# A change to a kernel

A Trainium2 kernel in raw Bass. Each change is traced through the code before it is run; then its result is given, and at the end why.

## The inputs

From the reference program:

~~~python
D_MODEL = 1024
BATCH = 1
SEQ = 512
DEPTH = 2
HEAD_DIM = 64
A_WIDTH = D_MODEL // 2
A_HEADS = A_WIDTH // HEAD_DIM
CHUNK = 128
B_WIDTH = D_MODEL // 2
CONV_WIDTH = 31
IN_WIDTH = 2 * A_WIDTH + 2 * B_WIDTH
ATTN_HEADS = D_MODEL // HEAD_DIM
DILATED_PATTERNS = ((128, 1), (512, 4), (2048, 16))
BLOCK = 128
ROPE_THETA = 10000.0
D_FF = 2816
FFN_CONV_WIDTH = 3
EPS = 1e-6
NEG = -1e30
NSA_Q_HEADS = 6
NSA_KV_HEADS = 2
NSA_HPG = NSA_Q_HEADS // NSA_KV_HEADS
NSA_WIDTH = NSA_Q_HEADS * HEAD_DIM
N_BRANCH = 3
NSA_KV_COLS = N_BRANCH * 2 * NSA_KV_HEADS * HEAD_DIM
CMP_BLOCK = 32
CMP_STRIDE = 16
CMP_HIDDEN = 64
SEL_BLOCK = 64
SEL_TOP_N = 16
WINDOW = 512
FORCE_SCORE = 1.0e4
GLA_HEADS = 6
GLA_DK = 32
GLA_DV = 64
GLA_WIDTH = GLA_HEADS * GLA_DV
GLA_GATE_RANK = 16
GLA_GATE_NORM = 16.0
GLA_CHUNK = 64
POOL_WINDOWS = (2, 4, 8, 16)
POOL_GROUPS = 4
POOL_GROUP = 64
POOL_WIDTH = POOL_GROUPS * POOL_GROUP
MIX_WIDTH = NSA_WIDTH + GLA_WIDTH + POOL_WIDTH
D_FF_2 = 4 * D_MODEL
def setup_inputs(seed=0):
    out = dict(first_inputs(seed))
    for name, value in second_inputs(seed + 1).items():
        if name != "x":
            out[name + "_2"] = value
    return out
def setup_inputs(seed=0):
    import zlib
    import numpy as np
    out = dict(_drawn_inputs(seed))
    spreads = {}
    factors = {'even_norm_g': 2.928,
     'even_b_in': 2.966,
     'even_v_ln_g': 8.0,
     'even_v_ln_b': 8.0,
     'even_b_s': 5.792,
     'even_conv_ln_g': 4.707,
     'even_conv_ln_b': 5.315,
     'odd_norm_g': 8.0,
     'ffn_norm_g': 2.909,
     'ffn_conv_b': 2.888,
     'cmp_pos_2': 22.687,
     'gla_b_gate_2': 8.0,
     'gla_norm_g_2': 23.32,
     'pool_scale_2': 22.406,
     'cmp_w1_2': 2.687}
    for name, (base, spread) in spreads.items():
        noise = np.random.default_rng([zlib.crc32(name.encode()), seed]).standard_normal(out[name].shape)
        drawn = base * np.exp(spread * noise) if base else spread * noise
        out[name] = jnp.asarray(drawn.astype(out[name].dtype))
    for name, factor in factors.items():
        out[name] = (out[name] * factor).astype(out[name].dtype)
    return out
~~~

## The kernel

This version passes the check below. Parts that the changes do not touch are left out, as marked.

~~~python
from contextlib import ExitStack
import numpy as np
import concourse.bass as bass
from concourse import mybir
F32 = mybir.dt.float32
F32R = mybir.dt.float32r
I32 = mybir.dt.int32
ALU = mybir.AluOpType
ACT = mybir.ActivationFunctionType
AX = mybir.AxisListType
P = 128
T = 512
TT = T // P
# ... lines 14 to 17 left out
HC = HALF // P
TAPS = 31
# ... lines 20 to 32 left out
GLA_CHUNK = 64
GLA_CHUNKS = T // GLA_CHUNK
DEPTH2 = 2
# ... lines 36 to 38 left out
ALPHA = float((2 * DEPTH2) ** 0.25)
# ... lines 40 to 44 left out
RANK = 16
# ... lines 46 to 48 left out
GATE_ROW = 32
# ... lines 50 to 67 left out
for _l in range(DEPTH2):
    VECS += [(f"gla_norm_g{_l}", 3), (f"pool_scale{_l}", 2), (f"ln1_g{_l}", DC), (f"ln1_b{_l}", DC),
             (f"ln2_g{_l}", DC), (f"ln2_b{_l}", DC)]
VEC_AT = {}
VEC_COLS = 0
for _n, _w in VECS:
    VEC_AT[_n] = VEC_COLS
    VEC_COLS += _w
VEC_EVEN = VEC_AT["odd_norm_g"]
TABLES = [("identity", P), ("ones", P), ("eps", 2), ("swap2", P), ("cumulate", P), ("head_mean", P),
          ("dilated", T), ("causal", T), ("cos", T), ("sin", T), ("cos2", T), ("sin2", T),
          ("cmp_mask", TT * N_CMP), ("inv_count", 2 * POOL_PAD),
          ("inv_window", 2), ("bias_row", 1), ("gla_mask", P)]
TAB_AT = {}
TAB_COLS = 0
for _n, _w in TABLES:
    TAB_AT[_n] = (TAB_COLS, _w)
    TAB_COLS += _w
TAB_EVEN = TAB_AT["swap2"][0]
# ... lines 87 to 92 left out
FIRST = 5
ADD = {n: 2 * HC + (FIRST + 1) * i for i, n in enumerate(f"ln{a}_{l}" for l in range(DEPTH2) for a in (1, 2))}
ORDER = (2, 3, 4, 5, 6, 7, 0, 1)
CENT = {n: 2 * HC + DC * i for i, n in enumerate(ADD)}
PART = {n: 1 + 2 * i for i, n in enumerate(ADD)}
NORM, _at = {}, 0
for _i, (_n, _w) in enumerate([("even", DC), ("v", HC), ("conv", HC), ("f0", DC), ("odd", DC), ("f1", DC), ("final", DC)]
# ... lines 100 to 105 stand in the diff
    _at += _w
H_FILL = {n: DC * i for i, n in enumerate(
    ["even", "even_out", "f0", "odd", "f1"] + [f"{a}{l}" for l in range(DEPTH2) for a in ("in", "out", "up")])}
XR = {n: DC * i for i, n in enumerate(
    ["f0", "odd", "f1", "final"] + [f"{a}{l}" for l in range(DEPTH2) for a in ("ln1_", "half", "ln2_")])}
def z_bank(s):
    return (s + (s >= Z_OG)) % 2
def make_tables():
    t = {}
    i = np.arange(P)
    t["identity"] = np.eye(P)
    t["ones"] = np.ones((P, P))
    t["eps"] = np.tile([EPS, LN_EPS], (P, 1))
    swap2 = np.zeros((P, P))
    half, half2 = HD // 2, 8
    for base in (0, HD):
        for d in range(half2):
            swap2[base + half2 + d, base + d] = -1.0
            swap2[base + d, base + half2 + d] = 1.0
    t["swap2"] = swap2
    pos = np.arange(T, dtype=np.float32)
    inv = (np.float32(10000.0) ** (-np.arange(half, dtype=np.float32) / np.float32(half))).astype(np.float32)
# ... lines 128 to 130 left out
    inv2 = (np.float32(500000.0) ** (-np.arange(half2, dtype=np.float32) * np.float32(2.0) / np.float32(16))).astype(np.float32)
    ang2 = (pos[None, :] * inv2[:, None]).astype(np.float32)
    cos2, sin2 = np.ones((HD, T)), np.zeros((HD, T))
# ... lines 134 to 136 left out
    same = (i[:, None] // GLA_CHUNK) == (i[None, :] // GLA_CHUNK)
    t["cumulate"] = same & (i[:, None] <= i[None, :])
    t["gla_mask"] = same & (i[:, None] <= i[None, :])
    t["head_mean"] = ((i[:, None] // HD) == (i[None, :] // HD)) / HD
    dist = P * (3 - np.arange(T)[None, :] // P) + i[:, None] - np.arange(T)[None, :] % P
# ... lines 142 to 145 left out
    token = P * np.arange(TT)[None, :, None] + i[:, None, None]
    last = CMP_STRIDE * np.arange(N_CMP)[None, None, :] + CMP_BLOCK - 1
    t["cmp_mask"] = np.where(last <= token, 0.0, BIG).reshape(P, TT * N_CMP)
    count, window = np.zeros((P, 2, POOL_PAD)), np.zeros((P, 2))
    for g, w in enumerate((2, 4, 8, 16)):
        rows = slice(HD * (g % 2), HD * (g % 2) + HD)
        count[rows, g // 2, :] = 1.0 / np.minimum(np.arange(POOL_PAD) + 1, w)
# ... lines 153 to 155 left out
    return np.concatenate([np.asarray(t[n], np.float32).reshape(P, w) for n, w in TABLES], axis=1)
def program(nc, wstream, xt, vecs, tables, spatial_w, spatial_b, gate_w, pool_w, cmp_w1, cmp_w2, cmp_p, out):
    with ExitStack() as ctx:
        def sb(name, shape, dt=F32, scope=ctx):
            return scope.enter_context(nc.sbuf_tensor(name, shape, dt))
        def sem(name):
            return ctx.enter_context(nc.semaphore(name))
        PS = ctx.enter_context(nc.psum_tensor("PS", [P, 8, T], F32))
        TAB = sb("TAB", [P, TAB_COLS])
        sb("FILL", [P, TAB_FILL])
        X = sb("X", [P, DC, T])
# ... lines 167 to 172 left out
        RSTD = sb("RSTD", [P, T])
        STD = sb("STD", [P, T])
        VEC = sb("VEC", [P, VEC_COLS])
        WARM = sb("WARM", [P, len(NORM)])
        def vec(name, j=0):
            return VEC[:, VEC_AT[name] + j:VEC_AT[name] + j + 1]
        def tab(name):
            at, w = TAB_AT[name]
            return TAB[:, at:at + w]
        with ExitStack() as even:
            NB = sb("NB", [P, DC, T], scope=even)
            CB = sb("CB", [P, HC, PAD + T], scope=even)
# ... lines 185 to 187 left out
            V = sb("V", [P, HC, T], scope=even)
# ... lines 189 to 194 left out
            RSTDV = sb("RSTDV", [P, T], scope=even)
        TAPD = Y[:].rearrange("p a b -> p (a b)")[:, 0:TAPS * P].rearrange("p (k m) -> p k m", m=P)
        with ExitStack() as ffn:
            sb("FILLF", [P, SCOPE_FILL], scope=ffn)
            NBF = sb("NBF", [P, DC, T], scope=ffn)
# ... lines 200 to 205 left out
        with ExitStack() as odd:
# ... lines 207 to 219 left out
            PB = sb("PB", [P, 2, 1280], scope=odd)
# ... lines 221 to 224 left out
        with ExitStack() as mixer:
# ... lines 226 to 251 left out
            PU = sb("PU", [P, 2, POOL_PAD + T], scope=mixer)
# ... lines 253 to 270 left out
        def keys_high(b, e, rows=slice(0, P)):
# ... lines 272 to 277 left out
        with ExitStack() as ffn2:
            sb("FILL2", [P, SCOPE_FILL], scope=ffn2)
            NB2 = sb("NB2", [P, DC, T], scope=ffn2)
# ... lines 281 to 293 left out
        y_done = sem("y_done")
        x_ready = sem("x_ready")
        h_hi = sem("h_hi")
        h_lo = sem("h_lo")
        n_sq = sem("n_sq")
        n_part = sem("n_part")
        n_sum = sem("n_sum")
# ... lines 301 to 306 stand in the diff
        e_z = sem("e_z")
        e_sig = sem("e_sig")
        e_glu = sem("e_glu")
        e_gelu = sem("e_gelu")
        e_conv = sem("e_conv")
        e_diag = sem("e_diag")
        e_conv3 = sem("e_conv3")
# ... lines 314 to 402 left out
        ROW_AT = {3: 0, 2: 512, 0: 896, 1: 1024}
# ... lines 404 to 409 left out
        def _(sp):
            def load_x(n):
                w = DC // X_PARTS
                sp.dma_start(X[:, n * w:(n + 1) * w, :], xt[:, n * w:(n + 1) * w, :]).then_inc(x_loaded[n], 16)
# ... lines 414 to 428 left out
            for n in range(DC):
                sp.wait_ge(x_new, DC * (2 * DEPTH2 - 1) + n + 1)
                sp.dma_start(out[:, n, :], X[:, n, :]).then_inc(out_stored, 16)
            sp.wait_ge(out_stored, 16 * DC)
        @block.gpsimd
        def _(pool):
# ... lines 435 to 439 left out
            for l in range(DEPTH2):
                pool.wait_ge(tile_done, L_IN[l])
                for dst, src in ((GW, gate_w), (PW, pool_w), (W2, cmp_w2), (CP, cmp_p), (W1, cmp_w1)):
                    pool.dma_start(dst[:], src[l]).then_inc(m_loaded, 16)
                pool.memset(PU[:, :, 0:POOL_PAD], 0.0)
                pool.memset(AT[:], 0.0).then_inc(m_zero, 1)
                for n in range(2):
# ... lines 447 to 449 left out
                    src, width = PU[:, n, :], 1
                    for dst in (PA, PD) if n == 0 else (PA, PD, PA, PD):
                        first = 2 * width - 1
                        pool.tensor_tensor(dst[:, first:], src[:, first:], src[:, first - width:POOL_PAD + T - width], ALU.add)
                        pool.drain()
                        src, width = dst, 2 * width
                    for half, win in ((0, PA), (1, PD)):
                        rows = slice(half * HD, (half + 1) * HD)
                        early = tab("inv_count")[rows, n * POOL_PAD:(n + 1) * POOL_PAD]
                        pool.tensor_tensor(win[rows, 0:POOL_PAD], win[rows, POOL_PAD:2 * POOL_PAD], early, ALU.mult)
                        pool.drain()
                        pool.tensor_scalar(win[rows, 2 * POOL_PAD:], win[rows, 2 * POOL_PAD:],
                                           tab("inv_window")[rows, n:n + 1], None, ALU.mult)
# ... lines 463 to 470 left out
        def _(act):
            def split_hi(i, c, first=False):
                b = c % 2
                act.wait_ge(w_loaded[b], 16 * (i + c // 2 + 1))
                if not first:
                    act.wait_ge(tile_done, 2 * i + c - 1)
                act.activation(WH[:, b, :], RAW[:, b, :], ACT.Copy).then_inc(w_hi, 1)
            def squares(buf, src, order, ready, base):
                for q, n in enumerate(order):
                    act.wait_ge(ready, base + q + 1)
                    act.activation(buf[:, n, :], src[:, n, :], ACT.Square).then_inc(n_sq, 1)
            def bring_root(nm):
                n = NORM[nm][1]
                act.activation(WARM[:, n:n + 1], tab("ones")[:, 0:1], ACT.Sqrt)
            def root(nm, bank, width):
# ... lines 486 to 492 stand in the diff
                    act.activation(HH[:, n, :], buf[:, n, :], ACT.Copy).then_inc(h_hi, 1)
            def fill_scaled(buf, gain, waits):
                for n in range(DC):
                    act.wait_ge(*waits[n])
                    act.activation(HH[:, n, :], X[:, n, :], ACT.Identity, scale=vec(gain, n)).then_inc(h_hi, 1)
                    act.activation(buf[:, n, :], X[:, n, :], ACT.Square).then_inc(n_sq, 1)
            def new_x(nm):
                return [(x_ready, XR[nm] + n + 1) for n in range(DC)]
            split_hi(0, 0, first=True)
            act.wait_ge(c_loaded, 32)
            bring_root("even")
            fill_scaled(NB, "even_norm_g", [(x_loaded[n * X_PARTS // DC], 16) for n in range(DC)])
            split_hi(0, 1, first=True)
            root("even", 2, D)
            for j in range(HC):
# ... lines 508 to 512 left out
                act.activation(SIG[:], ZE[:, 1, :], ACT.Sigmoid, bias=vec("even_b_in", 12 + j)).then_inc(e_sig, 1)
            def gelu(s):
                j = s - 2 * HC
                act.wait_ge(e_z, s + 1)
                dst = V[:, j, :] if j < HC else U[:, j - HC, :]
                act.activation(dst, ZE[:, s % 2, :], ACT.Gelu_apprx_tanh,
                               bias=vec("even_b_in", 4 + j if j < HC else j - HC)).then_inc(e_gelu, 1)
# ... lines 520 to 522 left out
            for j in range(HC):
# ... lines 524 to 526 left out
                for k in range(*DIAG_PARTS[j:j + 2]):
                    ins = act.activation(TAPD[:, k, :], tab("identity"), ACT.Identity,
                                         scale=vec("even_conv_w", (HC - 1) * TAPS + k))
                ins.then_inc(e_diag, 1)
            squares(NB, V, range(HC), n_cent, 0)
# ... lines 532 to 535 left out
            for n in range(HC):
                act.wait_ge(n_row, ROWS["v"] + n + 1)
                act.activation(V[:, n, :], NB[:, n, :], ACT.Identity, scale=vec("even_v_ln_g", n),
                               bias=vec("even_v_ln_b", n)).then_inc(e_vaff, 1)
# ... lines 540 to 548 left out
            act.activation(CONV[:, HC - 1, :], PS[:, 7, :], ACT.Identity, bias=vec("even_conv_b", HC - 1)).then_inc(e_kept3, 1)
            gelu(15)
            squares(NB, CONV, range(HC), n_cent, HC)
# ... lines 552 to 557 left out
            for n in range(HC):
                if n % 2 == 0:
                    split_hi(0, E_OUT + 2 + n // 2)
                act.wait_ge(n_row, ROWS["conv"] + n + 1)
                act.activation(Y[:, HC + n, :], NB[:, n, :], ACT.Silu, scale=vec("even_conv_ln_g", n),
                               bias=vec("even_conv_ln_b", n))
# ... lines 564 to 568 left out
            def conv_ffn(l):
# ... lines 570 to 575 left out
                def last_tap(i, b, first=False):
# ... lines 577 to 580 left out
                    act.activation(ACCS[:, b, :], ZF[:, b, :], ACT.Identity, scale=w[:, 2:3], bias=w[:, 3:4]).then_inc(f_acc, 1)
# ... lines 582 to 606 left out
            def exps(u, PB=PB, NEGMAX=NEGMAX, SUM=SUM):
                for q, i in enumerate(ROW_ORDER):
                    for e in range(2):
                        w = (i + 1) * P
                        act.wait_ge(at_max, 8 * u + 2 * q + e + 1)
                        row = PB[:, e, ROW_AT[i]:ROW_AT[i] + w]
                        act.activation(row, row, ACT.Exp, scale=-1.0, bias=NEGMAX[:, 4 * e + i:4 * e + i + 1],
                                       accum_out=SUM[:, 4 * e + i:4 * e + i + 1]).then_inc(at_exp, 1)
            def keep_pt(u, PT=PT):
                for e in range(2):
                    for part, cols in enumerate((slice(0, T), slice(T, 1280))):
                        act.wait_ge(at_pt, 4 * u + 2 * e + part + 1)
                        act.activation(PT[:, e, cols], head_banks(e)[:, cols], ACT.Copy).then_inc(at_ptc, 1)
# ... lines 620 to 688 left out
            def layer_norm(nm, fill):
# ... lines 690 to 692 left out
                bias = nm.replace("_", "_b")
                for n in range(DC):
                    act.wait_ge(n_row, ROWS[nm] + n + 1)
                    if fill is not None:
                        act.activation(HH[:, n, :], NB2[:, n, :], ACT.Identity, bias=vec(bias, n)).then_inc(h_hi, 1)
                    act.activation(X[:, n, :], NB2[:, n, :], ACT.Identity, bias=vec(bias, n)).then_inc(x_new, 1)
            def mix_layer(l):
# ... lines 700 to 734 left out
                def gate_logs():
# ... lines 736 to 741 left out
                    act.activation(LS[:], LS[:], ACT.Ln, bias=1.0).then_inc(g_soft, 1)
# ... lines 743 to 756 left out
                def inverse():
                    act.wait_ge(g_q, l + 1)
                    act.activation(GA[:], BC[:], ACT.Exp, scale=-1.0).then_inc(g_inv, 1)
# ... lines 760 to 770 left out
                def cmp_exp(jj):
                    act.wait_ge(c_sm, 2 * (NSA_PAIRS * l + jj) + 2)
                    act.activation(PC[:], PC[:], ACT.Exp, scale=-1.0).then_inc(c_x, 1)
# ... lines 774 to 795 left out
                def gla_root(n):
                    act.wait_ge(g_ms, 3 * l + n + 1)
                    act.wait_ge(g_ki, l + 1)
                    act.activation(SD[n], PS[:, 4, :], ACT.Sqrt, bias=tab("eps")[:, 0:1]).then_inc(g_sd, 1)
# ... lines 800 to 905 left out
            def square_ffn(l):
                for half in range(2):
# ... lines 908 to 916 left out
                    last = l == DEPTH2 - 1 and half == 1
# ... lines 918 to 920 left out
            for l in range(DEPTH2):
# ... lines 922 to 924 left out
                layer_norm(f"ln2_{l}", None if l == DEPTH2 - 1 else H_FILL[f"in{l + 1}"])
        @block.tensor
        def _(pe):
            def project(i, c, bank=None):
                b = c % 2
                bank = b if bank is None else bank
                pe.wait_ge(w_lo, 2 * i + c + 1)
                for k in range(DC):
                    w = slice(k * P, (k + 1) * P)
                    pe.matmul(PS[:, bank, :], WH[:, b, w], HH[:, k, :], start=(k == 0), stop=False)
                    pe.matmul(PS[:, bank, :], WH[:, b, w], HL[:, k, :], start=False, stop=False)
                    last = pe.matmul(PS[:, bank, :], WL[:, b, w], HH[:, k, :], start=False, stop=(k == DC - 1))
                    if k == DC - 1:
                        last.then_inc(tile_done, 1)
            def add_rows(i, c, rh, rl, first, final, frees=None, order=ORDER):
                b = c % 2
                pe.wait_ge(w_lo, 2 * i + c + 1)
                for n in order if first else range(DC):
                    if frees and n in frees:
                        pe.wait_ge(*frees[n])
                    w = slice(n * P, (n + 1) * P)
                    pe.matmul(PS[:, n, :], WH[:, b, w], rh, start=first, stop=False)
                    pe.matmul(PS[:, n, :], WH[:, b, w], rl, start=False, stop=False)
                    last = pe.matmul(PS[:, n, :], WL[:, b, w], rh, start=False, stop=final)
                    if final and n != DC - 1:
                        last.then_inc(y_done, 1)
                last.then_inc(tile_done, 1)
            def sum_rows(buf, bank, waits, done, part=None):
                for q, (n, *wait) in enumerate(waits):
                    pe.wait_ge(*wait)
                    pe.matmul(PS[:, bank, :], tab("ones"), buf[:, n, :], start=(q == 0),
                              stop=(part is None and q == len(waits) - 1)).then_inc(done, 1)
                if part:
                    pe.wait_ge(*part)
                    pe.matmul(PS[:, bank, :], tab("ones"), MU[:], start=False, stop=True).then_inc(done, 1)
            def sum_squares(buf, n, bank, nm, final, ready=None):
                pe.wait_ge(*(ready or (n_sq, NORM[nm][0] + n + 1)))
# ... lines 962 to 967 stand in the diff
                for step in range(DC + behind):
                    for b in range(tiles):
                        k = step - b * behind
                        if not 0 <= k < DC:
                            continue
                        w = slice(k * P, (k + 1) * P)
# ... lines 974 to 979 left out
                    if buf and step >= behind:
                        sum_squares(buf, step - behind, 2, nm, step == DC + 1)
            pe.wait_ge(c_loaded, 32)
            first_tiles(0, H_FILL["even"], 1, NB, "even")
# ... lines 984 to 993 left out
                    last = pe.matmul(PS[:, 7, :], TAPD[:, k, :], CB[:, HC - 1, k:k + T], start=(k == 0), stop=(k == TAPS - 1))
                    if k == TAPS - 1:
                        last.then_inc(e_conv3, 1)
            for s in range(1, 12):
                tile(s)
            taps(0)
# ... lines 1000 to 1006 stand in the diff
            for t in range(TT):
                for n in range(HC):
                    pe.wait_ge(e_vaff, n + 1)
                    last = pe.transpose(PS[:, 2 + t, n * P:(n + 1) * P], V[:, n, t * P:(t + 1) * P], tab("identity"))
                last.then_inc(e_vt, 1)
            taps(2)
# ... lines 1013 to 1023 left out
            for n in range(HC):
                sum_squares(NB, n, 7, "conv", n == HC - 1)
            frees = {n: (e_y, n - 1) for n in (3, 4, 5)} | {7: (n_std, NORM["conv"][1] + 1), 0: (e_z, 16)}
# ... lines 1027 to 1030 left out
            def conv_ffn(l):
                base = F_UP[l] // 2
                first_tiles(base, H_FILL[f"f{l}"], 1, NBF, f"f{l}")
# ... lines 1034 to 1054 left out
            def scores(short, full, frees):
                for i in ROW_ORDER:
                    w = (i + 1) * P
                    for e in range(2):
                        bank = 2 + 3 * e + ROW_AT[i] // T
                        if i and bank in frees:
                            pe.wait_ge(*frees[bank])
                        short(head_banks(e)[:, ROW_AT[i]:ROW_AT[i] + w], e, slice(i * P, w), slice(0, w), i > 0)
                for i in ROW_ORDER:
                    w = (i + 1) * P
                    for e in range(2):
                        last = full(head_banks(e)[:, ROW_AT[i]:ROW_AT[i] + w], e, slice(i * P, w), slice(0, w), i != 2)
# ... lines 1067 to 1087 left out
            def turn_v(j):
                pe.wait_ge(o_v, j + 1)
                for t in range(TT):
                    last = pe.transpose(PS[:, 4 + 3 * (t // 2), T // 2 + (t % 2) * P:T // 2 + (t % 2 + 1) * P],
                                        VRAW[:, t * P:(t + 1) * P], tab("identity"))
                last.then_inc(o_turn, 1)
            def pair_scores(j):
                def short(out, e, qs, ks, start):
                    own = slice(e * HD, (e + 1) * HD)
# ... lines 1097 to 1134 left out
            for t in range(TT):
                last = pe.transpose(PS[:, 0, t * P:(t + 1) * P], VRAW[:, t * P:(t + 1) * P], tab("identity"))
            last.then_inc(o_turn, 1)
            pe.wait_ge(o_vt, PAIRS)
            values(PAIRS - 1, VT)
            for k in range(DC):
                pe.wait_ge(o_lo, k + 1)
                if k == 0:
                    pe.wait_ge(o_lo, DC)
                add_rows(0, O_OUT + k, OH[:, k, :], OL[:, k, :], k == 0, k == DC - 1)
# ... lines 1145 to 1157 stand in the diff
                    if s == Z_OG:
                        kept(s - 1)
                    elif s == Z_OG + 1:
                        pe.wait_ge(v_kept, 2 * l + 2)
                    elif s >= 2:
                        kept(s - 2)
# ... lines 1164 to 1168 left out
                def gate_logits():
                    kept(Z_GATE)
                    for t in range(TT):
                        last = pe.transpose(PS[:, 6, t * P:(t + 1) * P], ZT[:, Z_GATE, t * P:(t + 1) * P], tab("identity"))
# ... lines 1173 to 1178 left out
                def cumulate():
                    pe.wait_ge(g_ls, l + 1)
                    for a in range(2):
                        for t in range(TT):
                            last = pe.matmul(PS[0:GK, 4 + a, t * P:(t + 1) * P], LS[:, t, a * GK:(a + 1) * GK], tab("cumulate"),
                                             start=True, stop=True)
                    last.then_inc(g_cum, 1)
                def swap(q):
# ... lines 1187 to 1189 left out
                    pe.matmul(PS[:, SWAPS[q][1], :], tab("swap2"), ZT[:, SWAPS[q][0], :], start=True, stop=True)\
                      .then_inc(r_swap, 1)
                def hidden(kv):
                    pe.wait_ge(c_tb, 2 * l + kv + 1)
                    for t in range(CMP_BLOCK):
                        for g in range(2):
                            rows = slice(g * HD, (g + 1) * HD)
# ... lines 1197 to 1199 left out
                def turn_values(b):
                    kept((Z_VS, Z_VW)[b])
                    for t in range(TT):
                        last = pe.transpose(PS[:, (3, 1)[b], t * P:(t + 1) * P], ZT[:, (Z_VS, Z_VW)[b], t * P:(t + 1) * P],
                                            tab("identity"))
# ... lines 1205 to 1211 left out
                def cmp_scores(jj):
                    pe.wait_ge(c_kept, l + 1)
                    pe.wait_ge(r_done, 6 * l + 3 + jj)
                    for i in range(TT):
                        for e in range(2):
                            rows = slice(e * HD, (e + 1) * HD)
# ... lines 1218 to 1280 left out
                def within(n):
# ... lines 1282 to 1285 left out
                    for t in range(TT):
                        cols = slice(t * P, (t + 1) * P)
# ... lines 1288 to 1293 left out
                def gla_values(n):
# ... lines 1295 to 1303 left out
                    for c in range(1, GLA_CHUNKS):
                        cols = slice(c * GLA_CHUNK, (c + 1) * GLA_CHUNK)
# ... lines 1306 to 1311 left out
                def gla_squares(n):
# ... lines 1313 to 1315 left out
                    pe.matmul(PS[:, 4, :], tab("head_mean"), ZT[:, SQ[n], :], start=True, stop=True).then_inc(g_ms, 1)
# ... lines 1317 to 1432 left out
            for l in range(DEPTH2):
# ... lines 1434 to 1438 left out
        def _(dve):
# ... lines 1440 to 1443 left out
            def mean(bank, width, ready, count):
                dve.wait_ge(ready, count)
                dve.tensor_scalar(MU[:], PS[:, bank, :], 1.0 / width, None, ALU.mult)
                dve.drain()
            def squares_part(buf, first, nm):
                for n in range(first + 1, DC):
                    dve.wait_ge(n_sq, NORM[nm][0] + n + 1)
                    ins = dve.tensor_tensor(buf[:, first, :], buf[:, first, :], buf[:, n, :], ALU.add)
                    if n < DC - 1:
                        dve.drain()
                ins.then_inc(n_part, 1)
            def centre(buf, order):
                for n in order:
                    dve.tensor_tensor(buf[:, n, :], buf[:, n, :], MU[:], ALU.subtract).then_inc(n_cent, 1)
            def spread(nm, rstd=RSTD):
# ... lines 1459 to 1468 stand in the diff
            def low(buf, n, fill):
                dve.wait_ge(h_hi, fill + n + 1)
                dve.tensor_tensor(HL[:, n, :], buf[:, n, :], HH[:, n, :].bitcast(F32), ALU.subtract).then_inc(h_lo, 1)
            def low_scaled(n, gain, fill):
                dve.wait_ge(h_hi, fill + n + 1)
                dve.scalar_tensor_tensor(HL[:, n, :], X[:, n, :], vec(gain, n), HH[:, n, :].bitcast(F32), ALU.mult,
                                         ALU.subtract).then_inc(h_lo, 1)
            def add_out(out_no, last_slot, scale=None, gain=None, fill=None):
                for n in range(DC):
# ... lines 1478 to 1481 left out
                    if scale is None:
                        dve.tensor_tensor(X[:, n, :], X[:, n, :], PS[:, n, :], ALU.add).then_inc(x_ready, 1)
                    else:
                        dve.scalar_tensor_tensor(X[:, n, :], X[:, n, :], scale, PS[:, n, :], ALU.mult, ALU.add)\
                           .then_inc(x_ready, 1)
                    if gain and n:
                        low_scaled(n - 1, gain, fill)
                if gain:
                    low_scaled(DC - 1, gain, fill)
# ... lines 1491 to 1495 left out
            spread("even")
            def normed(s):
# ... lines 1498 to 1502 left out
                dve.tensor_tensor(ZE[:, s % 2, :], PS[:, s % 2, :], RSTD[:], ALU.mult).then_inc(e_z, 1)
            def glu(j):
# ... lines 1505 to 1507 left out
                dve.scalar_tensor_tensor(CB[:, j, PAD:], ZE[:, 0, :], vec("even_b_in", 8 + j), SIG[:], ALU.add, ALU.mult)\
                   .then_inc(e_glu, 1)
            def tap(n, k, before):
                src = CB[:, n, k:k + T]
                w = vec("even_conv_w", n * TAPS + k)
                if k == 0:
                    ins = dve.tensor_scalar(CONV[:, n, :], src, w, vec("even_conv_b", n), ALU.mult, ALU.add)
                else:
                    dve.wait_ge(e_conv, before)
                    ins = dve.scalar_tensor_tensor(CONV[:, n, :], src, w, CONV[:, n, :], ALU.mult, ALU.add)
                ins.then_inc(e_conv, 1)
            def two_chunks(first, last):
                for k in range(first, last):
                    for n in range(2):
                        tap(n, k, 2 * k + n - 1)
            def third_chunk(first, last):
                for k in range(first, last):
# ... lines 1525 to 1528 left out
            def mix_y(n):
                dve.wait_ge(e_mix, n + 1)
                dve.tensor_tensor(MIX[:, n % 2, :].rearrange("p (a b) -> p a b", a=TT),
                                  PS[:, 2 + n, :].rearrange("p (a b) -> p a b", a=TT),
                                  BS[:, n:n + 1, :].to_broadcast([P, TT, P]), ALU.add)
                dve.drain()
                dve.wait_ge(e_gelu, HC + n + 1)
                dve.tensor_tensor(Y[:, n, :], MIX[:, n % 2, :], U[:, n, :], ALU.mult).then_inc(e_y, 1)
# ... lines 1537 to 1540 left out
                    glu(s // 2)
                taps = (0, 0, 0, 0, 3, 2, 2, 2, 2, 3, 2, 3)[s]
                two_chunks(done, done + taps)
                done += taps
            two_chunks(done, done + 6)
            mean(2, HALF, n_add, HC)
            centre(V, range(HC))
# ... lines 1548 to 1556 stand in the diff
            third_chunk(0, 22)
            step(15)
            third_chunk(22, TAPS)
            dve.wait_ge(s_loaded, 32)
            mean(6, HALF, n_add, 2 * HC)
            centre(CONV, range(HC))
            mix_y(0)
# ... lines 1564 to 1570 left out
            spread("conv", RSTDV)
            for n in range(HC):
                dve.tensor_tensor(NB[:, n, :], CONV[:, n, :], RSTDV[:], ALU.mult).then_inc(n_row, 1)
# ... lines 1574 to 1580 left out
            add_out(0, E_OUT + DC - 1, gain="ffn_norm_g0", fill=H_FILL["f0"])
            def conv_ffn(l, out_no, gain, fill):
# ... lines 1583 to 1585 left out
                spread(f"f{l}")
                def normed(i, b, first=False):
                    if not first:
                        dve.wait_ge(f_conv, 2 * FC * l + 2 * i + b - 1)
                    dve.wait_ge(tile_done, 2 * (base + i) + b + 1)
                    dve.tensor_tensor(ZF[:, b, :], PS[:, b, :], RSTD[:], ALU.mult).then_inc(f_z, 1)
                def taps(i, b):
                    w = VEC[:, bass.ds(VEC_AT[cv] + 8 * i + 4 * b, 4)]
                    dve.wait_ge(f_acc, 2 * FC * l + 2 * i + b + 1)
                    for back in (1, 2):
                        acc = ACCS[:, b, back:T]
                        ins = dve.scalar_tensor_tensor(acc, ZF[:, b, 0:T - back], w[:, 2 - back:3 - back], acc, ALU.mult, ALU.add)
# ... lines 1598 to 1600 left out
                def gated(i, first=False):
                    if not first:
# ... lines 1603 to 1605 left out
                    dve.tensor_tensor(MID[:], SG[:], ACCS[:, 1, :], ALU.mult).then_inc(f_mid, 1)
# ... lines 1607 to 1610 left out
                for b in range(2):
                    normed(0, b, first=True)
                    split_lo(base, b + 2)
                    taps(0, b)
                def pair(i, first=False):
                    normed(i, 0)
                    split_lo(base + i, 2)
                    gated(i - 1, first)
# ... lines 1619 to 1635 left out
            def maxima(u, mask, PB=PB, NEGMAX=NEGMAX, SUM=SUM):
                for q, i in enumerate(ROW_ORDER):
                    for e in range(2):
                        w = (i + 1) * P
                        row = slice(ROW_AT[i], ROW_AT[i] + w)
# ... lines 1641 to 1645 left out
            def divide(u, gates=None, PB=PB, SUM=SUM, RCP=RCP):
                for e in range(2):
# ... lines 1648 to 1653 left out
                    for i in range(TT):
                        row = PB[:, e, ROW_AT[i]:ROW_AT[i] + (i + 1) * P]
# ... lines 1656 to 1658 left out
            def rope(dst, side, j, c):
                dve.wait_ge(o_raw, 2 * j + side + 1)
                dve.tensor_tensor(dst, PS[:, c % 2, :], COSR, ALU.mult).then_inc(o_cos, 1)
                dve.tensor_tensor(RT[:, side, :], RT[:, side, :], SINR, ALU.mult)
                dve.drain()
                dve.tensor_tensor(dst, dst, RT[:, side, :], ALU.add).then_inc(o_rope, 1)
            def low_q(j):
                dve.wait_ge(o_high, 2 * j + 2)
                for e in range(2):
                    own, other = slice(e * HD, (e + 1) * HD), slice((1 - e) * HD, (2 - e) * HD)
                    ins = dve.scalar_tensor_tensor(QS[other, e, :], QR[own, :], -SCORE_SCALE, QS[own, e, :].bitcast(F32),
                                                   ALU.mult, ALU.subtract)
                ins.then_inc(o_low, 1)
            def low_k(j):
                dve.wait_ge(o_high, 2 * j + 1)
                for e in range(2):
                    own = slice(e * HD, (e + 1) * HD)
                    ins = dve.tensor_tensor(KL[own, :], KR[own, :], KS[own, e, :].bitcast(F32), ALU.subtract)
                ins.then_inc(o_low, 1)
            def normed_v(m, c, b):
                dve.wait_ge(tile_done, O_QKV + 6 * m + c + 1)
                dve.tensor_tensor(VRAW[:], PS[:, b, :], RSTD[:], ALU.mult).then_inc(o_v, 1)
# ... lines 1681 to 1686 left out
            spread("odd")
            dve.tensor_tensor(COSR, tab("cos"), RSTD[:], ALU.mult)
            dve.tensor_tensor(SINR, tab("sin"), RSTD[:], ALU.mult)
# ... lines 1690 to 1717 left out
            divide(PAIRS - 1)
            normed_v(0, 3 * PAIRS - 1, 1)
            heads_low(PAIRS - 1)
            for k in range(DC):
                split_lo(0, O_OUT + k + 1)
            add_out(2, O_OUT + DC - 1, gain="ffn_norm_g1", fill=H_FILL["f1"])
# ... lines 1724 to 1730 stand in the diff
                    dve.wait_ge(x_ready, XR[nm] + n + 1)
                    if n > FIRST + 1:
                        dve.drain()
                    ins = dve.tensor_tensor(MU[:], X[:, FIRST, :] if n == FIRST + 1 else MU[:], X[:, n, :], ALU.add)
                ins.then_inc(n_part, 1)
                if slot:
                    split_lo(0, slot)
# ... lines 1738 to 1748 stand in the diff
                        dve.scalar_tensor_tensor(HL[:, n - 1, :], NB2[:, n - 1, :], vec(bias, n - 1), HH[:, n - 1, :].bitcast(F32),
                                                 ALU.add, ALU.subtract).then_inc(h_lo, 1)
            def mix_layer(l):
                z0 = L_IN[l]
                def lo(s):
                    split_lo(0, z0 + s)
# ... lines 1755 to 1762 left out
                def from_end():
                    dve.wait_ge(g_grow, l + 1)
                    for a in range(2):
                        bc = chunked(BC[:])[:, a]
                        ends = bc[:, :, GLA_CHUNK - 1:GLA_CHUNK].to_broadcast([GK, GLA_CHUNKS, GLA_CHUNK])
                        ins = dve.tensor_tensor(chunked(GB[:])[:, a], ends, bc, ALU.subtract)
                    ins.then_inc(g_diff, 1)
                def decay_queries():
                    kept(Z_GQ + 1)
                    q = ZT[0:GK, Z_GQ:Z_GQ + 2, :]
                    dve.scalar_tensor_tensor(q, q, GLA_DK ** -0.5, GA[:], ALU.mult, ALU.mult).then_inc(g_q, 1)
                def decay_keys():
                    kept(Z_GK + 1)
                    dve.wait_ge(g_end, l + 1)
                    dve.tensor_tensor(GB[:], ZT[0:GK, Z_GK:Z_GK + 2, :], GB[:], ALU.mult).then_inc(g_ke, 1)
                def inverse_keys():
                    dve.wait_ge(g_inv, l + 1)
                    k = ZT[0:GK, Z_GK:Z_GK + 2, :]
                    dve.tensor_tensor(k, k, GA[:], ALU.mult).then_inc(g_ki, 1)
                def turn(q):
                    dve.wait_ge(r_swap, 6 * l + q + 1)
                    z = ZT[:, SWAPS[q][0], :]
                    dve.tensor_tensor(z, z, tab("cos2"), ALU.mult)
                    dve.tensor_tensor(MU[:], PS[:, SWAPS[q][1], :], tab("sin2"), ALU.mult)
# ... lines 1787 to 1789 left out
                def low_queries(jj):
                    dve.wait_ge(k_high, 5 * l + 2 + jj)
                    for e in range(2):
                        own, other = slice(e * HD, (e + 1) * HD), slice((1 - e) * HD, (2 - e) * HD)
# ... lines 1794 to 1796 left out
                def low_keys(b):
                    dve.wait_ge(k_own, 2 * l + b + 1)
                    for e in range(2):
                        own = slice(e * HD, (e + 1) * HD)
# ... lines 1801 to 1832 left out
                def cmp_divide(jj):
# ... lines 1834 to 1846 left out
                    dve.tensor_tensor(PC[:], PC[:], share, ALU.mult).then_inc(c_p, 1)
# ... lines 1848 to 1899 left out
                def gla_gate(n):
                    dve.wait_ge(g_sil, l + 1)
                    o = ZT[:, Z_GV + n, :]
                    dve.tensor_tensor(o, o, ZT[:, Z_OG + n, :], ALU.mult).then_inc(g_y, 1)
# ... lines 1904 to 1984 left out
            def square_ffn(l):
                for half in range(2):
                    up = L_IN[l] + Z_TILES + DC + half * 2 * F2H
                    done = F2C * l + F2H * half
                    with dve.Fori(0, F2H // 2) as i:
                        for b in range(2):
                            dve.wait_ge(q_relu, done + 2 * i + b + 1)
                            dve.tensor_tensor(SB[:, b, :], RB[:, b, :], RB[:, b, :], ALU.mult).then_inc(q_sq, 1)
# ... lines 1993 to 2018 left out
def lay_out(a):
# ... lines 2020 to 2025 left out
        both = np.stack([up[:, :FF].reshape(D, FC, P), up[:, FF:].reshape(D, FC, P)], 2).reshape(D, 2 * FF)
# ... lines 2027 to 2031 left out
    for l in range(DEPTH2):
        w = a["w_in_2"][l]
        at = np.cumsum([0, 384, 768, 18, 192, 192, 384, 16, 384, 256])
        q, kv, gates, gq, gk, gv, rank, og, pu = (w[:, at[n]:at[n + 1]] for n in range(9))
        none = np.zeros((D, P), np.float32)
        first = np.concatenate([rank, none[:, :GATE_ROW - RANK], gates, none[:, :P - GATE_ROW - gates.shape[1]]], 1)
# ... lines 2038 to 2041 left out
        cols = np.concatenate([first, kv[:, 0], kv[:, 1], pu, *threes, gv, kv[:, 2], kv[:, 3], *head, kv[:, 4], kv[:, 5], og], 1)
# ... lines 2043 to 2092 left out
~~~

## The check

Each version is built for the chip and then run in the instruction-level simulator with its race detector on. The run must end, and the outputs must be finite and agree with the reference within bounds. A version can fail by a data race, a semaphore race, a deadlock, NaN or inf, wrong values, a read of memory that it has not written, or a refusal by the build. The simulator fills memory that was never written with NaN and refuses most reads of bytes that still belong to an earlier tile. The race detector takes semaphore waits and drains, with what follows from them, as order. Queue order serves between TensorE's matmuls and transposes, except in the row-tile case below; on another engine it does not order a compute instruction's write after an earlier compute instruction's read, whatever the distance. It also counts as data races, when nothing orders them, two engines on one PSUM bank and 32-partition quadrant, reads included; two matmuls from different row tiles of one tiling mode into one bank and quadrant; and two Pool instructions in which different Q7 cores both read or both write the same 16 partitions, the cores being counted from each operand's start partition. A wait on an engine's compute instruction covers its earlier compute instructions. Most reads of SBUF or PSUM bytes last written under another tensor's name are refused, padding included.

## Change 1, to the kernel above

~~~diff
--- before.py
+++ after.py
@@ -100,6 +100,8 @@
                               + [(f"ln{a}_{l}", DC) for l in range(DEPTH2) for a in (1, 2)]):
     NORM[_n] = (_at, _i)
     _at += _w
+WIDE = {n: i + 1 for i, n in enumerate(["v", "final"] + [f"ln{a}_{l}" for l in range(DEPTH2) for a in (1, 2)])}
+QUARTER = 32
 ROWS, _at = {}, 0
 for _n, _w in [("v", HC), ("conv", HC), ("final", DC)] + [(f"ln{a}_{l}", DC) for l in range(DEPTH2) for a in (1, 2)]:
     ROWS[_n] = _at
@@ -301,6 +303,8 @@
         n_add = sem("n_add")
         n_cent = sem("n_cent")
         n_std = sem("n_std")
+        n_inv = sem("n_inv")
+        n_wide = sem("n_wide")
         n_row = sem("n_row")
         e_pad = sem("e_pad")
         e_mask = sem("e_mask")
@@ -486,7 +490,8 @@
                 n = NORM[nm][1]
                 eps = tab("eps")[:, 1:2] if nm.startswith("ln") else tab("eps")[:, 0:1]
                 act.wait_ge(n_sum, n + 1)
-                act.activation(STD[:], PS[:, bank, :], ACT.Sqrt, scale=1.0 / width, bias=eps).then_inc(n_std, 1)
+                cols = slice(0, P if nm in WIDE else T)
+                act.activation(STD[:, cols], PS[:, bank, cols], ACT.Sqrt, scale=1.0 / width, bias=eps).then_inc(n_std, 1)
             def rows_hi(buf, base):
                 for n in range(DC):
                     act.wait_ge(n_row, base + n + 1)
@@ -962,6 +967,19 @@
                 last = pe.matmul(PS[:, bank, :], tab("ones"), buf[:, n, :], start=(n == 0), stop=final)
                 if final:
                     last.then_inc(n_sum, 1)
+            def sum_quarters(src, bank, ready, first, final):
+                pe.wait_ge(*ready)
+                for q in range(TT):
+                    last = pe.matmul(PS[q * QUARTER:(q + 1) * QUARTER, bank, 0:P], tab("ones")[:, 0:QUARTER],
+                                     src[:, q * P:(q + 1) * P], start=first, stop=final)
+                if final:
+                    last.then_inc(n_sum, 1)
+            def widen(nm, bank):
+                pe.wait_ge(n_inv, WIDE[nm])
+                for q in range(TT):
+                    row = slice(q * QUARTER, q * QUARTER + 1)
+                    last = pe.matmul(PS[:, bank, q * P:(q + 1) * P], tab("ones")[row, :], STD[row, P:2 * P], start=True, stop=True)
+                last.then_inc(n_wide, 1)
             def first_tiles(i, fill, tiles, buf=None, nm=None):
                 pe.wait_ge(w_lo, 2 * i + tiles)
                 behind = DC // 2 if tiles == 2 else 2 if buf else 0
@@ -1000,7 +1018,8 @@
             sum_rows(V, 2, [(n, e_gelu, n + 1) for n in range(HC)], n_add)
             tile(12)
             for n in range(HC):
-                sum_squares(NB, n, 3, "v", n == HC - 1)
+                sum_quarters(NB[:, n, :], 3, (n_sq, NORM["v"][0] + n + 1), n == 0, n == HC - 1)
+            widen("v", 4)
             tile(13)
             taps(1)
             tile(14)
@@ -1145,13 +1164,15 @@
             conv_ffn(1)
             pe.wait_ge(x_ready, XR["final"] + 3)
             for n in range(FIRST):
-                sum_squares(NBF, n, 2, "final", False)
-            sum_squares(NBF, FIRST, 2, "final", True, (n_part, 1))
+                sum_quarters(NBF[:, n, :], 2, (n_sq, NORM["final"][0] + n + 1), n == 0, False)
+            sum_quarters(NBF[:, FIRST, :], 2, (n_part, 1), False, True)
+            widen("final", 3)
             def layer_norm(nm):
                 sum_rows(X, 0, [(n, x_ready, XR[nm] + n + 1) for n in range(FIRST)], n_add, (n_part, PART[nm] + 1))
                 for n in range(FIRST):
-                    sum_squares(NB2, n, 3, nm, False)
-                sum_squares(NB2, FIRST, 3, nm, True, (n_part, PART[nm] + 2))
+                    sum_quarters(NB2[:, n, :], 3, (n_sq, NORM[nm][0] + n + 1), n == 0, False)
+                sum_quarters(NB2[:, FIRST, :], 3, (n_part, PART[nm] + 2), False, True)
+                widen(nm, 2)
             def mix_layer(l):
                 z0 = L_IN[l]
                 def tile(s):
@@ -1459,10 +1480,14 @@
                 dve.wait_ge(n_std, NORM[nm][1] + 1)
                 dve.reciprocal(rstd[:], STD[:])
                 dve.drain()
+            def spread_wide(nm):
+                dve.wait_ge(n_std, NORM[nm][1] + 1)
+                dve.reciprocal(STD[:, P:2 * P], STD[:, 0:P]).then_inc(n_inv, 1)
+                dve.wait_ge(n_wide, WIDE[nm])
             def rows(buf, src, gain, fill):
                 for n in range(DC + 1):
                     if n < DC:
-                        dve.scalar_tensor_tensor(buf[:, n, :], src[:, n, :], vec(gain, n), RSTD[:], ALU.mult, ALU.mult)\
+                        dve.scalar_tensor_tensor(buf[:, n, :], src[:, n, :], vec(gain, n), PS[:, 3, :], ALU.mult, ALU.mult)\
                            .then_inc(n_row, 1)
                     if n:
                         low(buf, n - 1, fill)
@@ -1548,9 +1573,9 @@
             two_chunks(done + 6, done + 7)
             step(12)
             two_chunks(done + 7, done + 9)
-            spread("v", RSTDV)
+            spread_wide("v")
             for n in range(HC):
-                dve.tensor_tensor(NB[:, n, :], V[:, n, :], RSTDV[:], ALU.mult).then_inc(n_row, 1)
+                dve.tensor_tensor(NB[:, n, :], V[:, n, :], PS[:, 4, :], ALU.mult).then_inc(n_row, 1)
             step(13)
             two_chunks(done + 9, TAPS)
             step(14)
@@ -1724,7 +1749,7 @@
             conv_ffn(1, 3, None, None)
             squares_part(NBF, FIRST, "final")
             split_lo(0, L_IN[0] + 1)
-            spread("final")
+            spread_wide("final")
             rows(X, X, "final_norm_g", H_FILL["in0"])
             def layer_norm(nm, fill, slot=None):
                 for n in range(FIRST + 1, DC):
@@ -1738,11 +1763,11 @@
                 mean(0, D, n_add, ADD[nm] + FIRST + 1)
                 centre(X, range(DC))
                 squares_part(NB2, FIRST, nm)
-                spread(nm)
+                spread_wide(nm)
                 gain, bias = nm.replace("_", "_g"), nm.replace("_", "_b")
                 for n in range(DC + 1):
                     if n < DC:
-                        dve.scalar_tensor_tensor(NB2[:, n, :], X[:, n, :], vec(gain, n), RSTD[:], ALU.mult, ALU.mult)\
+                        dve.scalar_tensor_tensor(NB2[:, n, :], X[:, n, :], vec(gain, n), PS[:, 2, :], ALU.mult, ALU.mult)\
                            .then_inc(n_row, 1)
                     if n and fill is not None:
                         dve.wait_ge(h_hi, fill + n)
~~~

### Trace

1. The hunks, in order.
- `WIDE` numbers six norms 1 to 6 ("v"=1, "final"=2, ln1_0=3, ln2_0=4, ln1_1=5, ln2_1=6); `QUARTER = 32`.
- New semaphores `n_inv`, `n_wide`.
- `root`: for a wide norm the Sqrt covers `STD[:, 0:128]` from `PS[:, bank, 0:128]`.
- New `sum_quarters` (four matmuls into partitions 32q..32q+31, columns 0:128) and `widen` (four K=1 matmuls into one bank, increments `n_wide`).
- "v": sums into bank 3, `widen("v", 4)`.
- "final": sums into bank 2, widen into bank 3. Layer norms: sums into bank 3, widen into bank 2.
- New `spread_wide`: reciprocal into `STD[:, 128:256]`, increments `n_inv`, waits `n_wide`. `rows` reads `PS[:, 3, :]`.
- "v" on VectorE reads `PS[:, 4, :]` in place of `RSTDV`.
- "final" calls `spread_wide`.
- `layer_norm` on VectorE calls `spread_wide` and reads `PS[:, 2, :]`.

2. Operands of `sum_quarters`. The stationary operand `tab("ones")[:, 0:32]` is K=128, M=32, the moving operand `src[:, q*128:(q+1)*128]` is K=128, N=128, and the output is [32, 128]. Both inputs start at partition 0, so all four share one row position. The outputs start at partitions 0, 32, 64, 96, which are the column tile positions. Is a start at 96 allowed? The Trainium skill, "TensorE: Matmul & The Clock Gate", gives tile positions at 0/32/64/96 taken from the operands' start partitions, and reports a measured 4×4 packing. The same page carries a warning about quadrant 3 in its XBUS table, so a refusal by the build keeps a small chance. Each matmul writes a different quadrant of the bank, so these four do not meet the bank rule.

3. Accumulation flags. For "v", n=0 gives `start=True` on q=0..3. The Trainium skill, "PSUM — Partial Sum Buffer", states that a start matmul clears the bits of its bank only on the quadrants it writes. So q=1 clears partitions 32-63 and leaves q=0's bits set. The later trips have `start=False` and add in each quadrant; the last has `stop=True`. For "final" and the layer norms n=0..4 and then FIRST=5 follow the same pattern. Partition 32q+r, column c ends with the sum of squares of token 128q+c. The accumulation is sound.

4. `n_sum` and `n_std`. `sum_quarters` increments `n_sum` once per norm, on the q=3 matmul of the final call, as `sum_squares` did. The count is unchanged, so `act.wait_ge(n_sum, n + 1)` is met by the same norm's increment. `root` reads all 128 partitions of columns 0:128; q=0..3 wrote 0-31, 32-63, 64-95, 96-127, which covers them. Does the increment on q=3 cover q=0..2? Yes: a wait on an engine's compute instruction covers its earlier compute instructions, and q=3 is issued last. The removed `sum_squares` calls carried one wait each (`n_sq` or `n_part`); the new calls pass the same pairs as `ready`.

5. The chain through `STD`. ScalarE writes `STD[:, 0:128]` and increments `n_std`; `dve.wait_ge(n_std, NORM[nm][1] + 1)` precedes the reciprocal, which writes `STD[:, 128:256]` under the same name and increments `n_inv`; `pe.wait_ge(n_inv, WIDE[nm])` precedes the read of `STD[row, P:2 * P]`. Every byte read is written first. The write to `STD[:, 128:256]` for "v" follows VectorE's full-width read in `spread("even")`, which ends in `dve.drain()`. The next full-width Sqrt ("conv") waits on `n_sum`, incremented by a matmul issued after `widen("v", 4)`; VectorE's `wait_ge(n_wide, 1)` and its later `n_cent` increments lie on the path to those squares, which orders that overwrite after TensorE's reads.

6. Counts of `n_inv` and `n_wide`. One increment each per wide norm, in the order v, final, ln1_0, ln2_0, ln1_1, ln2_1: values 1, 2, 3 up to 6 match `WIDE`. Each increment of `n_inv` beyond the first sits after VectorE's wait on the previous `n_wide`, which follows TensorE's previous wait. No wait can be met by another increment.

7. A cycle at "v"? TensorE now stops at `widen` before `tile(13)` until VectorE reaches `spread_wide("v")`. Before it VectorE runs `step(12)` and `two_chunks`; `tile(12)` is issued ahead of the sums, and `step(13)` comes after `spread_wide`. `split_lo` precedes the tile that needs it, and nothing printed has it wait on tile 13. The bodies of `step` and `tile`, and ScalarE's lines 532 to 535, are left out. On the printed lines no cycle closes.

8. The four matmuls of `widen`, run by hand for "v", bank 4.
- q=0: `row = slice(0, 1)`, operands at partition 0, output `PS[:, 4, 0:128]`.
- q=1: `row = slice(32, 33)`, operands at partition 32, output `PS[:, 4, 128:256]`.
- q=2: partition 64, output `PS[:, 4, 256:384]`.
- q=3: partition 96, output `PS[:, 4, 384:512]`.
The values are right in intent: ones[row] of shape [1, 128] times the inverse row gives token 128q+c on all partitions, and `start=True` on disjoint columns clears bits but no data. The row position follows the start partition of the operands, so the four are row tiles 0, 32, 64 and 96 of one shape, K=1 and M=128. Each writes all 128 partitions, so all four quadrants, of the same bank.

9. Does anything order them? The loop holds only `last = pe.matmul(...)`; the single wait `pe.wait_ge(n_inv, WIDE[nm])` stands before the loop and the single increment after it. No wait or drain lies between q=0 and q=1. Queue order does not serve across row tiles, and the check names two matmuls from different row tiles of one tiling mode into one bank and quadrant as a data race. The PSUM page cited in step 3 agrees: different row tiles may not access one bank at the same time, and disjoint columns do not help. The pair q=0, q=1 of `widen("v", 4)` is therefore an unordered conflict on bank 4 on every schedule.

10. Remaining places. The conflict repeats on bank 3 for "final" and bank 2 for each layer norm. The VectorE readers take one PSUM input each (`PS[:, 4, :]`, `PS[:, 3, :]`, `PS[:, 2, :]`), which is legal, after `wait_ge(n_wide, ...)`. Later overwrites: the transposes into `PS[:, 2 + t, ...]` reach bank 4 at t=2 after `wait_ge(e_vaff, n + 1)`, which follows `n_row`, so VectorE's reads are over. For "final", ScalarE reads bank 2 and VectorE bank 3, different banks. Some of the later writers of banks 2 and 3 in `mix_layer` are left out.

11. Weighing. Steps 3 to 7 close on the printed lines. Step 9 gives a fault that is certain, met at the first `widen` in the even layer. A refusal at build for the position 96 or for K=1 would come earlier but is only possible. The forecast is a data race on PSUM bank 4 between row tiles in `widen("v", 4)`.

Verdict before the run: it fails with a data race (chance of passing: 6 in 100).

### Result

The version failed with a data race.

~~~text
PsumBankConflict: PSUM bank conflict (core 0): PE WRITE(PS) and the earlier PE WRITE(PS) both use PSUM bank 4, partitions 0-31, and nothing orders them: the earlier instruction is PE instruction #351 and engine PE is only synchronized with PE instructions through #350. PSUM collision: two Tensor Engine matmuls from different row tiles (stationary operands at SBUF partitions 0 and 32, tiling mode 32x128) write the same PSUM bank quadrant (partitions 0-127 and 0-127) without ordering. The PE array runs different row tiles of one tiling mode concurrently; on trn2 this is NRT error 1004 (PSUM_COLLISION) at 4 or more fp32 columns per matmul and silently wrong sums at 1-2 columns.
Prior Instruction I-2854 :  PE Matmult wait:S[n_inv]>=1 out=[dt.float32@PS_set+2048:[[4096, 128], [1, 128]]] in=[dt.float32@STD_set+128:[[512, 1], [1, 128]], dt.float32@TAB_set+128:[[4001, 1], [1, 128]]] start_tensor_calc=True stop_tensor_calc=True tile_size=(32, 128) tile_position=(0, 0) 
Current Instruction I-2855 :  PE Matmult out=[dt.float32@PS_set+2176:[[4096, 128], [1, 128]]] in=[dt.float32@STD_set+16512:[[512, 1], [1, 128]], dt.float32@TAB_set+128160:[[4001, 1], [1, 128]]] start_tensor_calc=True stop_tensor_calc=True tile_size=(32, 128) tile_position=(32, 0) 
~~~

## Trying a fix

Step 9 found this fault: instructions I-2854 and I-2855 are q=0 and q=1 of `widen("v", 4)`, with operands at partitions 0 and 32, both writing bank 4 in tiling mode 32x128. The second of each such pair can be given a wait on its predecessor's completion, in every `widen`.

~~~diff
--- before.py
+++ after.py
@@ -979,6 +979,8 @@
                 for q in range(TT):
                     row = slice(q * QUARTER, q * QUARTER + 1)
-                    last = pe.matmul(PS[:, bank, q * P:(q + 1) * P], tab("ones")[row, :], STD[row, P:2 * P], start=True, stop=True)
-                last.then_inc(n_wide, 1)
+                    if q:
+                        pe.wait_ge(n_wide, TT * (WIDE[nm] - 1) + q)
+                    pe.matmul(PS[:, bank, q * P:(q + 1) * P], tab("ones")[row, :], STD[row, P:2 * P], start=True, stop=True)\
+                      .then_inc(n_wide, 1)
             def first_tiles(i, fill, tiles, buf=None, nm=None):
                 pe.wait_ge(w_lo, 2 * i + tiles)
@@ -1484,5 +1486,5 @@
                 dve.wait_ge(n_std, NORM[nm][1] + 1)
                 dve.reciprocal(STD[:, P:2 * P], STD[:, 0:P]).then_inc(n_inv, 1)
-                dve.wait_ge(n_wide, WIDE[nm])
+                dve.wait_ge(n_wide, TT * WIDE[nm])
             def rows(buf, src, gain, fill):
                 for n in range(DC + 1):
~~~

Each matmul now waits for the preceding row tile's increment, so no two are unordered in one bank. `n_wide` rises by four per norm, and VectorE waits for 4, 8, up to 24, so it reads only a complete bank. Later increments follow the counted ones, and no wait needs a later instruction. What remains is a fault this one hid: left-out users of banks 2, 3 and 4, or ScalarE's order around `tile(13)`. These look unlikely. Chance of passing: 85 in 100.

The patched version passed the check.

The run confirms the order within `widen` on banks 4, 3 and 2, and the counts 4 to 24; the patched version was not run on a chip. "Each matmul now waits" is true of q=1, 2 and 3: `if q:` leaves q=0 on `n_inv` alone, and it needs no predecessor. The patch cures the fault, keeps the four row tiles and gives up their overlap, which one bank does not allow. No other printed place needs mending.

## Why change 1 failed

Queue order between TensorE instructions does not extend across row tiles: matmuls from two row tiles of one tiling mode may not write one PSUM bank and quadrant unordered, even in disjoint columns. The check states this, and the Trainium skill, "PSUM — Partial Sum Buffer", agrees. Before the change `sum_squares` took 128-partition operands from partition 0, one row position. A chip would be harmed: each matmul of `widen` writes 128 fp32 columns, far above the 4 from which the collision error is reported.

The trace in hindsight. Step 9 decided it, on the row positions set out in step 8.

The doubts of steps 2 and 11 about position 96 and K=1 are settled for the build, which accepted both, and the patched version keeps both; on the chip they are not run. Step 7 rested on the left-out `step` and `tile`, and step 10 on left-out writers of banks 2 and 3. The patch leaves that code as it was, and the patched version passes in the simulator. The first run did not reach the repeats on banks 3 and 2; in the patched version they are ordered too, since all calls use the repaired `widen`.

To carry over. When a change adds matmuls whose operands are sliced at different start partitions (0, 32, 64, 96), check whether two of them, in one tiling mode, write one PSUM bank and quadrant with no wait or drain to order them. They are different row tiles, so neither queue order nor disjoint columns protects them.
